# A change to a kernel

A Trainium2 kernel in raw Bass. Each change is traced through the code before it is run; then its result is given, and at the end why.

## The inputs

From the reference program:

~~~python
D_MODEL = 1024
BATCH = 1
SEQ = 256
DEPTH = 1
DEC_BATCH = 1
DEC_SEQ = 64
PAST_LEN = 256
CHUNK = 64
Q_BLOCK = 128
A_HEADS = 8
A_DH = 64
A_DV = 2 * A_DH
B_HEADS = 16
B_DH = 64
ROPE_THETA = 500000.0
ROPE_DIMS = A_DH // 4
N_GROUPS = 4
EXP_PER_GROUP = 8
N_EXPERTS = N_GROUPS * EXP_PER_GROUP
TOP_K = 2
D_EXPERT = 256
EPS = 1e-6
NEG_INF = -1e30
A_QW = 2 * A_HEADS * A_DH
A_KW = 2 * A_HEADS * A_DH
A_VW = A_HEADS * A_DV
B_W = B_HEADS * B_DH
IN_COLS = A_QW + A_KW + A_VW + 3 * B_W + 2 * D_MODEL
kernel_name = 'hybrid_diffattn_stickbreak_hmoe_stream_step'
_drawn_inputs = setup_inputs
def setup_inputs(seed: int = 0) -> dict:
    key = jax.random.key(seed)
    ks = jax.random.split(key, 32)
    f32 = jnp.float32
    def nrm(k, shape, scale):
        return jax.random.normal(k, shape, dtype=f32) * scale
    D = D_MODEL
    return {
        'x_prompt': nrm(ks[0], (BATCH, SEQ, D), 1.0),
        'x_sample': nrm(ks[1], (DEC_BATCH, DEC_SEQ, D), 1.0),
        'cache_a_k': nrm(ks[2], (DEPTH, DEC_BATCH, PAST_LEN, 2 * A_HEADS, A_DH), 1.0),
        'cache_a_v': nrm(ks[3], (DEPTH, DEC_BATCH, PAST_LEN, A_HEADS, A_DV), 1.0),
        'cache_b_k': nrm(ks[4], (DEPTH, DEC_BATCH, PAST_LEN, B_HEADS, B_DH), 1.0),
        'cache_b_v': nrm(ks[5], (DEPTH, DEC_BATCH, PAST_LEN, B_HEADS, B_DH), 1.0),
        'c_prompt': nrm(ks[6], (BATCH, D), 1.0),
        'c_sample': nrm(ks[7], (DEC_BATCH, D), 1.0),
        'norm1_g': 1.0 + nrm(ks[8], (DEPTH, D), 0.02),
        'norm2_g': 1.0 + nrm(ks[9], (DEPTH, D), 0.02),
        'w_ada': nrm(ks[10], (DEPTH, D, 6 * D), 0.5 * D ** -0.5),
        'b_ada': nrm(ks[11], (DEPTH, 6 * D), 0.02),
        'w_in': nrm(ks[12], (DEPTH, D, IN_COLS), D ** -0.5),
        'a_qnorm_g': 1.0 + nrm(ks[13], (DEPTH, A_DH), 0.02),
        'a_knorm_g': 1.0 + nrm(ks[14], (DEPTH, A_DH), 0.02),
        'a_lam_q1': nrm(ks[15], (DEPTH, A_DH), 0.1),
        'a_lam_k1': nrm(ks[16], (DEPTH, A_DH), 0.1),
        'a_lam_q2': nrm(ks[17], (DEPTH, A_DH), 0.1),
        'a_lam_k2': nrm(ks[18], (DEPTH, A_DH), 0.1),
        'a_subln_g': 1.0 + nrm(ks[19], (DEPTH, A_DV), 0.02),
        'w_oa': nrm(ks[20], (DEPTH, A_VW, D), A_VW ** -0.5),
        'w_ob': nrm(ks[21], (DEPTH, B_W, D), B_W ** -0.5),
        'w_out': nrm(ks[22], (DEPTH, D, D), D ** -0.5),
        'w_rg': nrm(ks[23], (DEPTH, D, N_GROUPS), D ** -0.5),
        'b_rg': nrm(ks[24], (DEPTH, N_GROUPS), 0.01),
        'w_re': nrm(ks[25], (DEPTH, D, N_EXPERTS), D ** -0.5),
        'b_re': nrm(ks[26], (DEPTH, N_EXPERTS), 0.01),
        'w1': nrm(ks[27], (DEPTH, N_EXPERTS, D, D_EXPERT), D ** -0.5),
        'w3': nrm(ks[28], (DEPTH, N_EXPERTS, D, D_EXPERT), D ** -0.5),
        'w2': nrm(ks[29], (DEPTH, N_EXPERTS, D_EXPERT, D), D_EXPERT ** -0.5),
    }
def setup_inputs(seed=0):
    import zlib
    import numpy as np
    out = dict(_drawn_inputs(seed))
    spreads = {}
    factors = {'cache_b_k': 7.11,
     'cache_b_v': 3.284,
     'norm1_g': 3.039,
     'norm2_g': 6.121,
     'a_qnorm_g': 8.0,
     'a_knorm_g': 2.926,
     'a_lam_q1': 7.977,
     'a_lam_k1': 8.0,
     'a_lam_q2': 8.0,
     'a_lam_k2': 8.0,
     'a_subln_g': 8.0,
     'b_rg': 8.0,
     'b_re': 8.0,
     'cache_a_k': 8.0,
     'cache_a_v': 8.0}
    for name, (base, spread) in spreads.items():
        noise = np.random.default_rng([zlib.crc32(name.encode()), seed]).standard_normal(out[name].shape)
        drawn = base * np.exp(spread * noise) if base else spread * noise
        out[name] = __import__('jax').numpy.asarray(drawn.astype(out[name].dtype))
    for name, factor in factors.items():
        out[name] = (out[name] * factor).astype(out[name].dtype)
    return out
~~~

## The kernel

This version passes the check below. Parts that the changes do not touch are left out, as marked.

~~~python
from contextlib import ExitStack
import numpy as np
import concourse.bass as bass
from concourse import mybir
P = 128
D = 1024
KD = D // P
SEQ, DEC, PAST = 256, 64, 256
TOK = SEQ + DEC
TILES = 3
PADDED = TILES * P
A_HEADS, B_PAIRS = 8, 8
GROUPS, PER_GROUP = 4, 8
EXPERTS = GROUPS * PER_GROUP
PAIRS = EXPERTS // 2
RING = 3
FE = 256
# ... lines 18 to 23 stand in the diff
ADA_COLS = 256
UNIT = 3 * P
MIX_COLS = 256
ALU = mybir.AluOpType
ACT = mybir.ActivationFunctionType
AX = mybir.AxisListType.X
# ... lines 30 to 33 left out
C_ID, C_TRI, C_LT, C_ROPEC, C_ROPES = 0, 128, 256, 384, 432
C_TOK, C_THR, C_W4, C_W8, C_E = 480, 483, 488, 492, 500
C_ALL = 532
def shape_constants():
# ... lines 38 to 48 left out
    c[:, C_ROPES:C_ROPES + 48] = np.concatenate([-sin, sin], 2).reshape(P, 48)
    c[:, C_TOK:C_TOK + 3] = pos
    c[:, C_THR:C_THR + MAX_ROUNDS] = np.arange(MAX_ROUNDS) * SLOTS
    c[:, C_W4:C_W4 + 4] = 4 - np.arange(4)
# ... lines 53 to 59 stand in the diff
    return P if t < 2 else DEC
def build(nc, t_in, t_out):
    g = t_in
    ctx = ExitStack()
    with ctx:
        def sem(name):
            return ctx.enter_context(nc.semaphore(name))
        top = nc.sbuf_base
        end = top + nc.sbuf_bytes_remaining
        def place(name, shape, dt, at):
            assert at + 4 * int(np.prod(shape[1:])) <= end, name
            return nc.alloc_sbuf_tensor_at(name, shape, dt, offset=at)
        cursor = [(top + 31) // 32 * 32]
        def take(name, shape, dt=F32):
            at = cursor[0]
            cursor[0] += (4 * int(np.prod(shape[1:])) + 31) // 32 * 32
            return place(name, shape, dt, at)
        cst = take("cst", [P, C_ALL])
        ident = cst[:, C_ID:C_ID + P]
        tri_neg = cst[:, C_TRI:C_TRI + P]
        before = cst[:, C_LT:C_LT + P]
# ... lines 81 to 84 left out
        lam_rows = take("lam_rows", [P, 4, 64])
        lam_prod = take("lam_prod", [P, 2, 64])
        lam_sum = take("lam_sum", [P, 2])
        lam_exp = take("lam_exp", [P, 2])
        neg_lam = take("neg_lam", [P, 1])
        gqk = take("gqk", [P, 4, 64])
        vec_rows = take("vec_rows", [80, P])
        vec_cols = take("vec_cols", [P, 80])
        c_cols = take("c_cols", [P, KD, 32])
        lam_end = cursor[0]
        subln = take("subln", [P, 1])
        c_sig = take("c_sig", [80, P])
        mod = take("mod", [P, 48, 2])
        gain1 = take("gain1", [P, KD, 2])
# ... lines 99 to 105 left out
        x_sb = take("x_sb", [P, TILES, D])
        xnT = take("xnT", [P, KD, PADDED])
        hT_hi = take("hT_hi", [P, KD, PADDED], F32R)
        hT_lo = take("hT_lo", [P, KD, PADDED], F32R)
        oT_hi = take("oT_hi", [P, KD, TOK], F32R)
        oT_lo = take("oT_lo", [P, KD, TOK], F32R)
        hT_at = cursor[0] - 4 * (2 * KD * PADDED + 2 * KD * TOK)
        raw_at = cursor[0]
        raw = [take(f"raw{j}", [P, KD, UNIT]) for j in range(2)]
        split_at = cursor[0]
        w_hi = [take(f"w_hi{j}", [P, KD, UNIT], F32R) for j in range(2)]
        w_lo = [take(f"w_lo{j}", [P, KD, UNIT], F32R) for j in range(2)]
        attn_at = cursor[0]
        stage = [take(f"stage{j}", [P, TILES, UNIT]) for j in range(2)]
# ... lines 120 to 135 left out
        a_rec = take("a_rec", [P, 2, 3])
        osq = take("osq", [P, TILES, P])
        o_ss = take("o_ss", [P, 3])
        o_ln = take("o_ln", [P, 3])
# ... lines 140 to 153 stand in the diff
        b_vT = take("b_vT", [P, PADDED])
        b_v = [take(f"b_v{j}", [P, TILES, P]) for j in range(2)]
        b_ktok = [take(f"b_ktok{j}", [P, TILES, P]) for j in range(2)]
        b_kc = [take(f"b_kc{j}", [P, 2, P]) for j in range(2)]
# ... lines 158 to 162 left out
        sig = [place(f"sig{m}", [P, TOK], F32, attn_at + 4 * TOK * m) for m in range(2)]
        sig_r = [place(f"sig_r{m}", [P, TOK], F32, attn_at + 4 * TOK * (2 + m)) for m in range(2)]
        late = attn_at + 16 * TOK
        g1b = place("g1b", [P, 2, D], F32, late)
        wtmp = place("wtmp", [P, TILES, MIX_COLS], F32, late + 8192)
        ew = []
        cursor[0] = ew_at = (end - RING * 2 * 4 * (2 * KD * FE + 2 * D)) // 32 * 32
        for q in range(2 * RING):
            ew.append((take(f"e{q}_w1", [P, KD, FE]), take(f"e{q}_w3", [P, KD, FE]), take(f"e{q}_w2", [P, 2, D])))
        ya, yb = (place(n, [P, TILES, D], F32, ew_at + 2 * 4 * (2 * KD * FE + 2 * D) * (j + 1)) for j, n in enumerate(("ya", "yb")))
        cursor[0] = hT_at
        g2b = take("g2b", [P, 2, D])
        rows_at = cursor[0]
        xn2 = place("xn2", [P, TILES, D], F32, rows_at)
        h2tok = place("h2tok", [P, TILES, D], F32, rows_at)
        xg = [take(f"xg{q}", [P, D]) for q in range(RING)]
        y_at = cursor[0]
        y_sb = [take(f"y_sb{j}", [P, D]) for j in range(2)]
# ... lines 181 to 185 left out
        assert cursor[0] <= ew_at
        cursor[0] = hT_at - 4 * KD * PADDED
# ... lines 188 to 190 left out
        assert cursor[0] <= hT_at
# ... lines 192 to 194 left out
        assert cursor[0] <= lam_end
# ... lines 196 to 224 left out
        assert cursor[0] <= y_at + 8 * D
        ps = ctx.enter_context(nc.psum_tensor("ps", [P, 8, 512], F32))
        h2_dram = nc.dram_tensor("h2_rows", [PADDED, D], F32).ap()
        tab_dram = nc.dram_tensor("slot_table", [MAX_ROUNDS * SLOTS * EXPERTS, 3], F32).ap()
        y_dram = nc.dram_tensor("expert_rows", [1 + 2 * TOK, D], F32).ap()
        small_in = sem("small_in"); rows_in = sem("rows_in"); x_in = sem("x_in"); router_in = sem("router_in")
        setup_done = sem("setup_done"); zero_ready = sem("zero_ready")
        c_act = sem("c_act"); c_dve = sem("c_dve"); vecT_done = sem("vecT_done"); vec_ready = sem("vec_ready")
        raw_loaded = [sem(f"raw_loaded{j}") for j in range(2)]
        ada_in = [sem(f"ada_in{n}") for n in range(4)]; late_in = [sem(f"late_in{n}") for n in range(2)]
        ada_used = sem("ada_used"); late_used = sem("late_used")
        first_out = sem("first_out"); late_out = sem("late_out"); mod_T = sem("mod_T"); mod_ready = sem("mod_ready")
# ... lines 237 to 243 stand in the diff
        a_sq = sem("a_sq"); a_ss = sem("a_ss"); a_rs = sem("a_rs"); a_scaled = sem("a_scaled"); a_roped = sem("a_roped")
        a_stored = [sem(f"a_stored{j}") for j in range(2)]
        a_qkT = sem("a_qkT"); a_qkT_act = sem("a_qkT_act"); a_qkT_dve = sem("a_qkT_dve")
        a_s = [sem(f"a_s{f}") for f in range(2)]
# ... lines 248 to 280 left out
        w_ada3 = g["w_ada"].rearrange("(k p) n -> p k n", p=P)
        prj3 = [g[n].rearrange("(k p) n -> p k n", p=P) for n in ("w_oa", "w_ob", "w_out")]
        def f32(ap):
            return ap.bitcast(F32)
        def ring_count(r, p):
            return r * len(range(p % RING, PAIRS, RING)) + p // RING + 1
# ... lines 287 to 330 stand in the diff
                sp.dma_start(kc[:], ks.rearrange("(t p) n -> p t n", p=P)[:, :, bass.ds(h * P, P)]).then_inc(s, 16)
                sp.dma_start(vc[:], vs.rearrange("(t p) n -> p t n", p=P)[:, :, bass.ds(h * P, P)]).then_inc(s, 16)
            def store(src_k, src_v, outs, h, s):
                kp, vp, kss, vss = outs
                for dst, src in ((kp, src_k), (vp, src_v)):
                    sp.dma_start(dst.rearrange("(t p) n -> p t n", p=P)[:, :, bass.ds(h * P, P)], src[:, 0:2, :]).then_inc(s, 16)
                for dst, src in ((kss, src_k), (vss, src_v)):
                    sp.dma_start(dst[:, bass.ds(h * P, P)], src[0:DEC, 2, :]).then_inc(s, 16)
            def a_cache_load(h, j, first):
                if not first:
# ... lines 341 to 343 left out
            def a_weights(h, j):
                sp.wait_ge(split_done, S_A + h + 1)
                load_unit(0, h + 2, j)
            def a_store(h, j):
                sp.wait_ge(a_roped, h + 1)
# ... lines 349 to 354 stand in the diff
            a_weights(1, 1)
            a_store(0, 0)
            for n in range(2):
# ... lines 358 to 365 left out
            for j in range(2):
                sp.wait_ge(split_done, S_A + 7 + j)
                load_prj(j, prj3[0] if j else w_in3[:, :, 6 * D:7 * D], 0)
# ... lines 369 to 375 left out
            def mix_loads(gate_col, prj, s0, c):
                for j in range(2):
                    units = sp.to_reg(s0 + 2 * c - 1 + j)
                    sp.wait_ge(small_in, 16)
                    sp.wait_ge(split_done, units)
                    load_prj(j, prj if j else w_in3[:, :, gate_col:gate_col + D], c)
            with sp.Fori(1, 4) as c:
                mix_loads(6 * D, prj3[0], S_MIXA, c)
            for j in range(2):
                sp.wait_ge(split_done, S_B - 1 + j)
                load_unit(3 * D, j, j)
            def b_iteration(p, j, load, first):
                if load:
                    sp.wait_ge(split_done, S_B + p + 1)
                    load_unit(3 * D, p + 2, j)
                if first:
# ... lines 392 to 417 left out
            with sp.Fori(1, 4) as c:
                mix_loads(7 * D, prj3[1], S_MIXB, c)
# ... lines 420 to 422 left out
            def load_pair(r, p):
                q, after = p % RING, sp.to_reg(PAIRS * r + max(p, 2))
                sp.wait_ge(small_in, 16)
# ... lines 426 to 430 left out
                sp.wait_ge(small_in, 16)
# ... lines 432 to 439 left out
            count = sp.alloc_register("sp_rounds")
            sp.reg_mov(count, 1)
            with sp.Fori(0, count) as r:
# ... lines 443 to 445 left out
                sp.reg_load(count, rnd_i[0:1, 0:1])
            for t in range(2):
                sp.wait_ge(y_done, t + 1)
                sp.dma_start(t_out["y_prompt"][t * P:(t + 1) * P], x_sb[:, t, :]).then_inc(stored, 16)
            sp.wait_ge(y_sample_done, 1)
            sp.dma_start(t_out["y_sample"], x_sb[0:DEC, 2, :]).then_inc(stored, 16)
# ... lines 452 to 455 left out
        def _(pe):
            def bank(b):
                return ps[:, b, :]
            def mm3(out, lhs_hi, lhs_lo, rhs_hi, rhs_lo, first, last):
                nc.tensor.matmul(out, lhs_hi, rhs_hi, start=first, stop=False, skip_group_check=True)
                nc.tensor.matmul(out, lhs_hi, rhs_lo, start=False, stop=False, skip_group_check=True)
                return nc.tensor.matmul(out, lhs_lo, rhs_hi, start=False, stop=last, skip_group_check=True)
            def mm(out, lhs, rhs, first, last=True):
                return nc.tensor.matmul(out, lhs, rhs, start=first, stop=last, skip_group_check=True)
# ... lines 465 to 467 left out
            nc.tensor.transpose(ps[:, 0, 0:80], vec_rows[:], ident[0:80, 0:80]).then_inc(vecT_done, 1)
            pe.wait_ge(vec_ready, 1)
            def ada(buf, out, done):
                n = ADA_COLS // len(out)
                for k in range(KD):
                    for m in range(len(out)):
                        last = mm(out[m], c_cols[:, k, :], buf[:, k, m * n:(m + 1) * n], k == 0, k == KD - 1)
                last.then_inc(done, 1)
            def rows_to_columns(src, k, b):
# ... lines 477 to 503 stand in the diff
                ada(ada_late[n], [ps[32 * b:32 * b + 32, 7, 384:512] for b in (2 * n, 2 * n + 1)], late_used)
            def mix_part(c, s0, j, first):
                rhs_hi, rhs_lo, done, used = ((hT_hi, hT_lo, x_g, x_e), (oT_hi, oT_lo, x_o, x_mix))[j]
                pe.wait_ge(split_done, s0 + 2 * c + j + 1)
                if not first:
                    pe.wait_ge(used, (0 if s0 == S_MIXA else 8) + 2 * c)
                for m in range(2):
                    sl = slice(m * P, (m + 1) * P)
                    for k in range(KD):
                        last = mm3(ps[:, 2 * j + m, 0:TOK], w_hi[j][:, k, sl], w_lo[j][:, k, sl],
                                   rhs_hi[:, k, 0:TOK], rhs_lo[:, k, 0:TOK], k == 0, k == KD - 1)
                last.then_inc(done, 1)
            def gate(c, s0, first):
                mix_part(c, s0, 0, first)
            def mix(c, s0, first):
                if not first:
                    gate(c, s0, False)
                mix_part(c, s0, 1, first)
            def proj_tile(h, j, t, first):
                if t == 0:
                    pe.wait_ge(split_done, S_A + h + 1)
                if not first:
# ... lines 526 to 533 stand in the diff
            def a_iteration(h, j, P_on, qk_on, s1_on, o_on, cache_value):
                jq = 1 - j
                if P_on:
                    proj_tile(h, j, 0, isinstance(h, int) and h == 0)
                if o_on:
# ... lines 539 to 546 left out
                    for t, pairs in ((0, ((0, v[:, 0, :]),)), (1, ((1, v[:, 0, :]), (2, v[:, 1, :]))),
                                     (2, ((3, vc[:, 0, :]), (4, vc[:, 1, :]), (5, v[:, 2, :])))):
                        for n, (blk, rhs) in enumerate(pairs):
                            last = mm(ps[:, 7, t * P:(t + 1) * P], aT[:, blk * P:(blk + 1) * P], rhs,
                                      n == 0, n == len(pairs) - 1)
                    last.then_inc(a_pv, 1)
                if s1_on:
                    pe.wait_ge(a_exp[0], h - 1)
                    for mp in range(2):
                        r = slice(64 * mp, 64 * mp + 64)
                        last = mm(ps[:, 5 + mp, 0:320], qkT[r, 256:384], qkT[r, 640:960], True)
# ... lines 558 to 563 left out
                if o_on:
                    l = h - 3
                    pe.wait_ge(a_on, l + 1)
                    for t in range(TILES):
                        last = nc.tensor.transpose(ps[:, 4, t * P:(t + 1) * P], o_n[:, t, :], ident)
                    last.then_inc(a_oT, 1)
                    ada_chunk(h, 0)
                if qk_on:
# ... lines 572 to 575 left out
                    for n, src in enumerate((st[:, 0, 0:P], st[:, 1, 0:P], st[:, 2, 0:P], st[:, 0, P:2 * P])):
                        nc.tensor.transpose(ps[:, 3, n * P:(n + 1) * P], src, ident)
# ... lines 578 to 580 left out
                    for n, src in enumerate((st[:, 1, P:2 * P], a_kc[jq][:, 0, :], a_kc[jq][:, 1, :], st[:, 2, P:2 * P])):
                        last = nc.tensor.transpose(ps[:, 4, n * P:(n + 1) * P], src, ident)
# ... lines 583 to 739 left out
            for u in range(4):
                pe.wait_ge(split_done, S_OUT + u + 1)
                for t in range(TILES):
# ... lines 743 to 747 left out
                    for k in range(KD):
                        sl = slice(t * P, min((t + 1) * P, TOK))
# ... lines 750 to 784 left out
            def gather_T(r, p):
# ... lines 786 to 793 left out
                for k in range(4, KD):
                    last = nc.tensor.transpose(ps[:, 1, (k - 4) * P:(k - 3) * P], xg[p % RING][:, k:D:KD], ident)
# ... lines 796 to 798 left out
            def hidden(r, p):
# ... lines 800 to 806 left out
                for w in range(2):
                    for k in range(KD):
                        for half in range(2):
                            c = slice(SLOTS * half, SLOTS * (half + 1))
                            last = mm(ps[c, 2 + j, w * FE:(w + 1) * FE], xgT[j][:, k, c], ew[2 * q + half][w][:, k, :],
# ... lines 812 to 815 left out
            def hid_T(r, p):
# ... lines 817 to 821 left out
                for m in range(2):
                    last = nc.tensor.transpose(ps[:, 4, m * P:(m + 1) * P], hid[j][:, m:FE:2], ident)
# ... lines 824 to 826 left out
            def down(r, p):
# ... lines 828 to 834 left out
                for part in range(2):
                    for m in range(2):
                        for half in range(2):
                            c = slice(SLOTS * half, SLOTS * (half + 1))
                            last = mm(ps[c, 5 + part, :], hidT[j][:, m, c], ew[2 * q + half][2][:, m, part * 512:(part + 1) * 512],
# ... lines 840 to 849 left out
                    if p:
                        down(r, p - 1)
                    hid_T(r, p)
                down(r, PAIRS - 1)
# ... lines 854 to 859 stand in the diff
            def root(dst, tmp, src, n, done):
                A(tmp, src, ACT.Ln, bias=eps[:, 0:1], scale=1.0 / n)
                act.drain()
                A(dst, tmp, ACT.Exp, scale=-0.5).then_inc(done, 1)
            def norm_rows(scratch, added=None):
                for t in range(TILES):
                    if added is not None:
                        act.wait_ge(o_added, added + t)
                    A(scratch[:, t, :], x_sb[:, t, :], ACT.Square, accum_out=stat[:, t:t + 1])
                act.drain()
                root(rstd[:], stat_ln[:], stat[:], D, n_rstd)
            def norm_out():
# ... lines 872 to 903 stand in the diff
                    act.wait_ge(a_staged, 3 * h)
                    if not (isinstance(h, int) and h == 1):
                        act.wait_ge(a_ss, h - 1)
# ... lines 907 to 911 left out
                if loaded is not None:
                    split(jq, loaded, None if isinstance(h, int) and h == 0 else (a_proj, 3 * h),
                          MIX_COLS if isinstance(h, int) and h >= 7 else UNIT)
                def stage_out(t):
# ... lines 916 to 921 left out
                    A(stage[j][:, t, :], ps[:, t, 0:UNIT], ACT.Copy).then_inc(a_staged, 1)
                if P_on:
                    stage_out(0)
                if o_on:
                    act.wait_ge(a_pv, h - 2)
                    A(osq[:], ps[:, 7, 0:PADDED].rearrange("p (t c) -> p t c", t=TILES), ACT.Square).then_inc(a_osq, 1)
                    act.wait_ge(a_oss, h - 2)
                    root(o_rs[:], o_ln[:], o_ss[:], P, a_ors)
                if s1_on:
                    act.wait_ge(a_max[1], h - 1)
                    for mp in range(2):
                        last = A(probs[mp][:, 384:704], ps[:, 5 + mp, 0:320], ACT.Exp, bias=a_nmx[:, mp, 2:3],
# ... lines 934 to 937 left out
                if o_on:
                    act.wait_ge(a_oT, h - 2)
                    A(oT_hi[:, bass.ds(h - 3, 1), :].rearrange("p a n -> p (a n)"), ps[:, 4, 0:TOK], ACT.Copy,
                      scale=subln[:, 0:1]).then_inc(a_ohi, 1)
                if qk_on:
                    act.wait_ge(a_qkT, h)
                    A(qkT[:, 0:512], ps[:, 3, :], ACT.Copy).then_inc(a_qkT_act, 1)
                if o_on:
                    act.wait_ge(late_used, 2 * h - 4)
                    A(late_rows[:, bass.ds((h - 3) * P, P)], ps[:, 7, 384:512], ACT.Copy).then_inc(late_out, 1)
                if P_on:
                    stage_out(2)
                if s1_on:
                    act.wait_ge(a_aT, h - 1)
                    A(aT[:, 0:512], ps[:, 3, :], ACT.Copy).then_inc(a_aT_act, 1)
                if qk_on:
                    act.wait_ge(a_max[0], h)
                    for mp in range(2):
                        for t, sl in ((0, slice(0, 128)), (1, slice(128, 384))):
                            last = A(probs[mp][:, sl], ps[:, 5 + mp, sl], ACT.Exp, bias=a_nmx[:, mp, t:t + 1],
# ... lines 958 to 966 left out
            def mix(c, s0, n0, next_loaded, first):
                for m in range(2):
# ... lines 969 to 971 left out
                    A(sig[m][:], ps[:, m, 0:TOK], ACT.Exp, scale=-1.0).then_inc(x_e, 1)
# ... lines 973 to 981 left out
            def b_iteration(p, j, P_on, z_on, w_on, loaded):
# ... lines 983 to 988 left out
                if P_on:
                    act.wait_ge(b_q, p + 1)
                    A(b_qT[j][:], ps[:, 0, 0:TOK], ACT.Copy, scale=0.125).then_inc(b_q_out, 1)
                if w_on:
                    act.wait_ge(b_o, p - 1)
                    A(oT_hi[:, bass.ds(p - 2, 1), :].rearrange("p a n -> p (a n)"), ps[:, 3, 0:TOK], ACT.Copy).then_inc(b_ohi, 1)
# ... lines 995 to 1010 left out
                if P_on:
# ... lines 1012 to 1014 left out
                    A(b_kT[j][:, 0:TOK], ps[:, 1, 0:TOK], ACT.Copy).then_inc(b_k_out, 1)
# ... lines 1016 to 1028 left out
            for s in range(2):
                act.wait_ge(gb_done, s + 1)
                A(g1b[:, s, :], ps[:, 4 + 2 * s:6 + 2 * s, :], ACT.Copy).then_inc(gb_ready, 1)
            act.wait_ge(x_mix, 16)
            A(oT_hi[:], xnT[:, :, 0:TOK], ACT.Copy).then_inc(m_hi, 1)
            for s in range(2):
                act.wait_ge(gb_done, s + 3)
                A(g2b[:, s, :], ps[:, 4 + 2 * s:6 + 2 * s, :], ACT.Copy).then_inc(gb_ready, 1)
# ... lines 1037 to 1041 left out
            for k in range(0, KD, 2):
                act.wait_ge(n_T, KD + k + 1)
                for s, sl in PADDED_SEQUENCES:
                    last = A(xnT[:, k, sl], ps[:, k, sl], ACT.Identity, scale=gain2[:, k, s:s + 1],
                             bias=mod[:, 24 + k, s:s + 1])
# ... lines 1047 to 1049 left out
            for t in range(TILES):
                for half in range(2):
                    act.wait_ge(r_T, 2 * t + half + 1)
                    A(h2tok[:, t, half * 512:(half + 1) * 512], ps[:, 2 + 2 * t + half, :], ACT.Copy).then_inc(r_rows, 1)
# ... lines 1054 to 1059 left out
            def columns_out(r, p):
                act.wait_ge(e_Ta, PAIRS * r + p + 1)
                act.wait_ge(e_h, PAIRS * r + p + 1)
                A(xgT[p % 2][:, 0:4, :], ps[:, 0, :].rearrange("p (k s) -> p k s", k=4), ACT.Copy).then_inc(e_xTa, 1)
            def expo(r, p):
                act.wait_ge(e_h, PAIRS * r + p + 3)
                act.wait_ge(e_hid, PAIRS * r + p + 1)
                A(h_e[p % 2][:], ps[:, 2 + p % 2, 0:FE], ACT.Exp, scale=-1.0).then_inc(e_exp, 1)
            def hid_out(r, p):
                act.wait_ge(e_hT, PAIRS * r + p + 3)
                act.wait_ge(e_y, PAIRS * r + p + 1)
                A(hidT[p % 2][:], ps[:, 4, 0:2 * P].rearrange("p (m s) -> p m s", m=2), ACT.Copy).then_inc(e_hTc, 1)
            def rows_out(r, p):
                act.wait_ge(e_y, PAIRS * r + p + 3)
                act.wait_ge(y_stored[p % 2], 16 * (8 * r + p // 2 + 1))
                A(y_sb[p % 2][:, 0:512], ps[:, 5, :], ACT.Copy, scale=row_w[:, p:p + 1]).then_inc(e_ya, 1)
# ... lines 1076 to 1087 left out
        def _(dve):
            V = nc.vector
            dve.wait_ge(c_act, 1)
            V.tensor_scalar(c_sig[64:80, :], c_sig[64:80, :], 1.0, None, ALU.add)
# ... lines 1092 to 1094 left out
            V.tensor_tensor(vec_rows[64:80, :], vec_rows[64:80, :], c_sig[64:80, :], ALU.mult).then_inc(c_dve, 1)
            dve.wait_ge(vecT_done, 1)
            V.tensor_copy(vec_cols[:], ps[:, 0, 0:80])
            V.memset(c_cols[:], 0.0)
# ... lines 1099 to 1111 stand in the diff
                    V.tensor_scalar(dst[:, t, :], x_sb[:, t, :], rstd[:, t:t + 1], None, ALU.mult).then_inc(n_scaled, 1)
            def norm_out():
                for k in range(1, KD, 2):
                    dve.wait_ge(n_T, k + 1)
                    V.tensor_copy(xnT[:, k, :], ps[:, 0 if k == KD - 1 else k, 0:PADDED]).then_inc(n_out_v, 1)
            def modulate(dst, src, k, gain, shift, sequences=SEQUENCES):
                for s, sl in sequences:
                    last = V.tensor_scalar(dst[:, k, sl], src[:, sl], gain[:, k, s:s + 1],
                                           mod[:, shift + k, s:s + 1], ALU.mult, ALU.add)
                return last
            def mod_columns(lo, parts, gain, scale_at, norm_at):
                for src in parts:
                    n = int(np.prod(src.shape[1:-1]))
# ... lines 1125 to 1131 stand in the diff
                V.scalar_tensor_tensor(gain[:], mod[:, scale_at:scale_at + KD, :], 1.0,
                                       vec_cols[:, norm_at:norm_at + KD].unsqueeze(2).broadcast_to([P, KD, 2]),
# ... lines 1134 to 1160 stand in the diff
                V.tensor_scalar(a_rec[:, 1, parts[0][0]:parts[-1][0] + 1], a_rec[:, 1, parts[0][0]:parts[-1][0] + 1],
                                neg_lam[:, 0:1], None, ALU.mult)
                for t, sl in parts:
                    V.tensor_scalar(amap[:, sl], probs[0][:, sl], a_rec[:, 0, t:t + 1], None, ALU.mult)
                dve.drain()
                for t, sl in parts:
                    last = V.scalar_tensor_tensor(amap[:, sl], probs[1][:, sl], a_rec[:, 1, t:t + 1], amap[:, sl],
                                                  ALU.mult, ALU.add)
                last.then_inc(a_comb, 1)
            def a_iteration(h, j, qk_on, s1_on, o_on, split_on):
                jq = 1 - j
                if qk_on:
                    dve.wait_ge(a_sq, h)
                    V.tensor_reduce(ss[:].rearrange("p (t n) -> p t n", t=TILES),
                                    sq[:].rearrange("p t (n c) -> p t n c", n=4), AX, ALU.add).then_inc(a_ss, 1)
                    dve.wait_ge(a_rs, h)
                    st = stage[jq][:, :, 0:256].rearrange("p t (n c) -> p t n c", n=4)
                    V.tensor_tensor(st, st, rs[:].rearrange("p (t n) -> p t n", t=TILES).unsqueeze(3).broadcast_to([P, TILES, 4, 64]),
                                    ALU.mult).then_inc(a_scaled, 1)
                if o_on:
                    dve.wait_ge(a_osq, h - 2)
                    V.tensor_reduce(o_ss[:], osq[:], AX, ALU.add).then_inc(a_oss, 1)
# ... lines 1183 to 1185 left out
                    V.tensor_tensor(o_n[:], ps[:, 7, 0:PADDED].rearrange("p (t c) -> p t c", t=TILES),
                                    o_rs[:].unsqueeze(2).broadcast_to([P, TILES, P]), ALU.mult).then_inc(a_on, 1)
                if s1_on:
                    dve.wait_ge(a_s[1], h - 1)
                    V.tensor_reduce(a_mx[:, :, 2:3], ps[:, 5:7, 0:320], AX, ALU.max)
                    dve.drain()
                    V.tensor_scalar(a_nmx[:, :, 2:3], a_mx[:, :, 2:3], -1.0, None, ALU.mult).then_inc(a_max[1], 1)
                    dve.wait_ge(a_exp[1], h - 1)
                    combine([(2, slice(384, 704))], 1)
                if o_on:
                    dve.wait_ge(a_ohi, h - 2)
                    dst = lambda x: x[:, bass.ds(h - 3, 1), :].rearrange("p a n -> p (a n)")
                    V.scalar_tensor_tensor(dst(oT_lo), ps[:, 4, 0:TOK], subln[:, 0:1], f32(dst(oT_hi)),
                                           ALU.mult, ALU.subtract).then_inc(a_olo, 1)
# ... lines 1200 to 1202 left out
                if split_on:
                    split(h + 1, jq, MIX_COLS if isinstance(h, int) and h >= 7 else UNIT)
# ... lines 1205 to 1207 left out
                if qk_on:
# ... lines 1209 to 1211 left out
                    V.tensor_reduce(a_mx[:, :, 0:1], ps[:, 5:7, 0:128], AX, ALU.max)
                    V.tensor_reduce(a_mx[:, :, 1:2], ps[:, 5:7, 128:384], AX, ALU.max)
                    dve.drain()
                    V.tensor_scalar(a_nmx[:, :, 0:2], a_mx[:, :, 0:2], -1.0, None, ALU.mult).then_inc(a_max[0], 1)
                    dve.wait_ge(a_exp[0], h)
                    combine([(0, slice(0, 128)), (1, slice(128, 384))], 0)
# ... lines 1218 to 1225 left out
            def mix(c, s0, n0, split_next):
# ... lines 1227 to 1236 left out
                for m in range(2):
                    dst = xnT[:, bass.ds(2 * c + m, 1), 0:TOK].rearrange("p a n -> p (a n)")
                    if n0:
                        V.tensor_tensor(sig_r[m][:], sig_r[m][:], ps[:, 2 + m, 0:TOK], ALU.mult)
                        dve.drain()
                        V.tensor_tensor(dst, dst, sig_r[m][:], ALU.add).then_inc(x_mix, 1)
                    else:
                        V.tensor_tensor(dst, sig_r[m][:], ps[:, 2 + m, 0:TOK], ALU.mult).then_inc(x_mix, 1)
# ... lines 1245 to 1253 left out
            def b_iteration(p, j, P_on, z_on, w_on, split_on, stored):
                jz = 1 - j
                if w_on:
                    dve.wait_ge(b_ohi, p - 1)
                    dst = lambda x: x[:, bass.ds(p - 2, 1), :].rearrange("p a n -> p (a n)")
                    V.tensor_tensor(dst(oT_lo), ps[:, 3, 0:TOK], f32(dst(oT_hi)), ALU.subtract).then_inc(b_olo, 1)
                if split_on:
                    split(S_B + p + 1, jz, MIX_COLS if isinstance(p, int) and p >= 7 else UNIT)
                if z_on:
# ... lines 1263 to 1266 left out
                    V.scalar_tensor_tensor(z_sp[1][:], ps[:, 6:8, 0:192], 0.0, z_na[1][:], ALU.max, ALU.add).then_inc(b_sp, 1)
# ... lines 1268 to 1270 left out
                    V.tensor_copy(b_ktok[jz][:], ps[:, 2, 0:PADDED].rearrange("p (t c) -> p t c", t=TILES)).then_inc(b_tk_out, 1)
# ... lines 1272 to 1274 left out
                    V.tensor_copy(b_v[jz][:], ps[:, 3, 0:PADDED].rearrange("p (t c) -> p t c", t=TILES)).then_inc(b_v_out, 1)
# ... lines 1276 to 1293 left out
            V.tensor_tensor(oT_lo[:], xnT[:, :, 0:TOK], f32(oT_hi[:]), ALU.subtract).then_inc(m_ready, 1)
            for u in range(4):
                for t in range(TILES):
# ... lines 1297 to 1299 left out
                    sl = slice(u * MIX_COLS, (u + 1) * MIX_COLS)
                    V.tensor_tensor(wtmp[0:r, t, :], ps[0:r, t + 3 * (u % 2), 0:MIX_COLS], g1b[0:r, t // 2, sl], ALU.mult)
                    dve.drain()
                    V.tensor_tensor(x_sb[0:r, t, sl], x_sb[0:r, t, sl], wtmp[0:r, t, :], ALU.add).then_inc(o_added, 1)
# ... lines 1304 to 1307 left out
            for k in range(1, KD, 2):
                dve.wait_ge(n_T, KD + k + 1)
                modulate(xnT, ps[:, 0 if k == KD - 1 else k, :], k, gain2, 24, PADDED_SEQUENCES).then_inc(n_out_v, 1)
# ... lines 1311 to 1326 left out
            V.tensor_tensor(lsub[:], lg[:, :, 0:4], bc(gmax[:], 4), ALU.subtract).then_inc(r_sub, 1)
# ... lines 1328 to 1345 left out
            V.tensor_tensor(e2[:], m2[:], m1[:], ALU.subtract).then_inc(r_e2, 1)
            for n, eh in enumerate((eh1, eh2)):
                dst = E1[n][:].rearrange("p t (g e) -> p t g e", g=GROUPS)
# ... lines 1349 to 1351 left out
            V.memset(M[DEC:P, 2, :], 0.0).then_inc(r_M, 1)
# ... lines 1353 to 1390 left out
            def swiglu(r, p):
# ... lines 1392 to 1400 left out
                V.tensor_tensor(hid[j][:], h_s[j][:], ps[:, 2 + j, FE:2 * FE], ALU.mult).then_inc(e_hid, 1)
            def rows_out(r, p):
                dve.wait_ge(e_y, PAIRS * r + p + 3)
                dve.wait_ge(y_stored[p % 2], 16 * (8 * r + p // 2 + 1))
                V.tensor_scalar(y_sb[p % 2][:, 512:1024], ps[:, 6, :], row_w[:, p:p + 1], None, ALU.mult).then_inc(e_yv, 1)
# ... lines 1406 to 1423 left out
            for t in range(2):
# ... lines 1425 to 1429 left out
                V.tensor_tensor(x_sb[:, t, :], x_sb[:, t, :], ya[:, t, :], ALU.add).then_inc(y_done, 1)
        @block.gpsimd
        def _(pool):
# ... lines 1433 to 1443 left out
            def rope(m, j, v_free):
# ... lines 1445 to 1458 left out
                G.tensor_tensor(x16, rope_x[:], rope_y[:], ALU.add).then_inc(a_roped, 1)
# ... lines 1460 to 1512 left out
            def gather(r, p):
# ... lines 1514 to 1518 left out
                G.indirect_dma_start(xg[p % RING][:], None, h2_dram,
                                     bass.IndirectOffsetOnAxis(ap=idx[:, p:p + 1], axis=0),
                                     bounds_check=PADDED - 1, oob_is_err=False).then_inc(gathered[p % RING], 16)
# ... lines 1522 to 1552 left out
            for t in (0, 2, 1):
                for n, dst in enumerate((ya, yb)):
                    first, r = 1 + n * TOK + t * P, rows_of(t)
                    pool.dma_start(dst[0:r, t, :], y_dram[first:first + r]).then_inc(back[t], 16)
# ... lines 1557 to 1561 left out
            G.tensor_tensor(x_sb[0:DEC, 2, :], x_sb[0:DEC, 2, :], ya[0:DEC, 2, :], ALU.add).then_inc(y_sample_done, 1)
# ... lines 1563 to 1586 left out
~~~

## The check

Each version is built for the chip and then run in the instruction-level simulator with its race detector on. The run must end, and the outputs must be finite and agree with the reference within bounds. A version can fail by a data race, a semaphore race, a deadlock, NaN or inf, wrong values, a read of memory that it has not written, or a refusal by the build. The simulator fills memory that was never written with NaN and refuses most reads of bytes that still belong to an earlier tile.

## Change 1, to the kernel above

~~~diff
--- before.py
+++ after.py
@@ -18,6 +18,7 @@
 SLOTS = 64
 MAX_ROUNDS = TOK // SLOTS
 EPS = 1e-6
+ADA_GROUP = (0, 0, 0, 1, 1, 1, 2, 3)
 NEG = -1e30
 NO_ROW = 1 << 16
 LAM_INIT = 0.2
@@ -53,7 +54,6 @@
     c[:, C_W8:C_W8 + 8] = 8 - np.arange(8)
     c[:, C_E:C_E + 32] = np.arange(32)
     return c
-DVE_K = 5
 SEQUENCES = ((0, slice(0, SEQ)), (1, slice(SEQ, TOK)))
 PADDED_SEQUENCES = ((0, slice(0, SEQ)), (1, slice(SEQ, PADDED)))
 def rows_of(t):
@@ -140,14 +140,15 @@
         o_rs = take("o_rs", [P, 3])
         o_n = take("o_n", [P, TILES, P])
         a_end = cursor[0]
-        ada_buf = [place(f"ada_buf{n}", [P, KD, ADA_COLS], F32, hT_at + 4 * KD * ADA_COLS * n) for n in range(4)]
-        assert hT_at + 16 * KD * ADA_COLS <= raw_at
-        first_rows = place("first_rows", [P, 2, ADA_COLS], F32, hT_at + 16 * KD * ADA_COLS)
-        assert hT_at + 16 * KD * ADA_COLS + 8 * ADA_COLS <= raw_at
+        ada_at = [hT_at + 8 * D * k for k in range(5)] + [(end - 24 * D) // 32 * 32 + 8 * D * k for k in range(3)]
+        ada_first = [place(f"ada_first{k}", [P, 2 * D], F32, ada_at[k]) for k in range(KD)]
+        first_rows = place("first_rows", [P, D // 2], F32, ada_at[4] + 8 * D)
+        assert ada_at[4] + 8 * D + 2 * D <= raw_at
         late_rows = place("late_rows", [P, D], F32, hT_at - 4 * KD * PADDED)
         ada_late = [take(f"ada_late{n}", [P, KD, ADA_COLS]) for n in range(2)]
         cursor[0] = a_end
         xn = place("xn", [P, TILES, D], F32, attn_at)
+        h_full = place("h_full", [P, KD, PADDED], F32, attn_at + 4 * (2 * TILES * UNIT + 8 * P))
         cursor[0] = attn_at
         b_qT = [take(f"b_qT{j}", [P, TOK]) for j in range(2)]
         b_kT = [take(f"b_kT{j}", [P, 640]) for j in range(2)]
@@ -237,7 +238,7 @@
         lam_dve = sem("lam_dve"); lam_act = sem("lam_act")
         n_rstd = sem("n_rstd"); n_scaled = sem("n_scaled"); n_T = sem("n_T")
         n_out_a = sem("n_out_a"); n_out_v = sem("n_out_v")
-        h_full = sem("h_full"); h_hi = sem("h_hi"); h_ready = sem("h_ready")
+        h_hi = sem("h_hi"); h_ready = sem("h_ready")
         split_hi = sem("split_hi"); split_done = sem("split_done");
         a_cache = [sem(f"a_cache{j}") for j in range(2)]
         a_proj = sem("a_proj"); a_staged = sem("a_staged")
@@ -287,44 +288,30 @@
         block = ctx.enter_context(nc.Block())
         @block.sync
         def _(sp):
-            sp.dma_start(cst[:], g["shape_constants"]).then_inc(small_in, 16)
             sp.dma_start(vec_rows[64:72, :], g["c_prompt"].rearrange("a (k p) -> (a k) p", p=P)).then_inc(small_in, 16)
             sp.dma_start(vec_rows[72:80, :], g["c_sample"].rearrange("a (k p) -> (a k) p", p=P)).then_inc(small_in, 16)
-            sp.dma_start(vec_rows[0:48, :], g["b_ada"].rearrange("(k p) -> k p", p=P)).then_inc(small_in, 16)
-            sp.dma_start(vec_rows[48:56, :], g["norm1_g"].rearrange("(k p) -> k p", p=P)).then_inc(small_in, 16)
-            sp.dma_start(vec_rows[56:64, :], g["norm2_g"].rearrange("(k p) -> k p", p=P)).then_inc(small_in, 16)
             def load_unit(base, h, j):
                 for n in range(3):
                     sp.dma_start(raw[j][:, :, n * P:(n + 1) * P],
                                  w_in3[:, :, bass.ds(base + n * D + h * P, P)]).then_inc(raw_loaded[j], 16)
-            def load_ada(c):
-                sp.dma_start(ada_buf[c % 4][:], w_ada3[:, :, c * ADA_COLS:(c + 1) * ADA_COLS]).then_inc(ada_in[c % 4], 16)
+            def load_first(k):
+                sp.dma_start(ada_first[k][:], w_ada3[:, k, 0:2 * D]).then_inc(ada_in[ADA_GROUP[k]], 16)
             def load_late(h, n):
                 if not (isinstance(h, int) and h == 0):
                     sp.wait_ge(late_used, 2 * h + n - 1)
                 sp.dma_start(ada_late[n][:], w_ada3[:, :, bass.ds((8 + 2 * h + n) * ADA_COLS, ADA_COLS)]).then_inc(late_in[n], 16)
-            load_ada(0)
-            load_ada(1)
-            sp.dma_start(x_sb[:, 0:2, :], g["x_prompt"][0].rearrange("(t p) d -> p t d", p=P)).then_inc(x_in, 16)
-            sp.dma_start(x_sb[0:DEC, 2, :], g["x_sample"][0]).then_inc(x_in, 16)
-            for n, name in enumerate(("a_lam_q1", "a_lam_k1", "a_lam_q2", "a_lam_k2")):
-                sp.dma_start(lam_rows[:, n, :], g[name].partition_broadcast(P)).then_inc(rows_in, 16)
-            for n in range(4):
-                sp.dma_start(gqk[:, n, :], g["a_qnorm_g" if n < 2 else "a_knorm_g"].partition_broadcast(P)).then_inc(rows_in, 16)
-            sp.dma_start(subln[:], g["a_subln_g"].rearrange("(p a) -> p a", a=1)).then_inc(rows_in, 16)
+            for k in range(6):
+                load_first(k)
+            load_unit(0, 0, 0)
+            for k in range(6, KD):
+                load_first(k)
+            load_unit(0, 1, 1)
             sp.dma_start(rw[:, :, 0:4], g["w_rg"].rearrange("(k p) n -> p k n", p=P)).then_inc(router_in, 16)
             sp.dma_start(rw[:, :, 4:36], g["w_re"].rearrange("(k p) n -> p k n", p=P)).then_inc(router_in, 16)
             sp.dma_start(rb[:, 0:4], g["b_rg"].rearrange("(a n) -> a n", a=1)).then_inc(router_in, 16)
             sp.dma_start(rb[:, 4:36], g["b_re"].rearrange("(a n) -> a n", a=1)).then_inc(router_in, 16)
             sp.wait_ge(zero_ready, 1)
             sp.dma_start(tab_dram.rearrange("(p n) a -> p (n a)", p=P), zero[:]).then_inc(tab_zero, 16)
-            load_ada(2)
-            load_ada(3)
-            load_unit(0, 0, 0)
-            for c in range(4, 8):
-                sp.wait_ge(ada_used, c - 3)
-                load_ada(c)
-            load_unit(0, 1, 1)
             def load_prj(j, src, c):
                 sp.dma_start(raw[j][:, :, 0:MIX_COLS], src[:, :, bass.ds(c * MIX_COLS, MIX_COLS)]).then_inc(raw_loaded[j], 48)
             def cache(kc, vc, ks, vs, h, s):
@@ -349,6 +336,7 @@
                 store(stage[j][:, :, P:2 * P], stage[j][:, :, 2 * P:3 * P],
                       [t_out[n] for n in ("a_k_prompt", "a_v_prompt", "a_k_sample", "a_v_sample")], h, a_stored[j])
             sp.wait_ge(n_T, KD)
+            sp.wait_ge(ada_used, KD)
             a_cache_load(0, 0, True)
             a_cache_load(1, 1, True)
             a_weights(0, 0)
@@ -477,27 +465,24 @@
                 for t in range(TILES):
                     last = nc.tensor.transpose(ps[:, b, t * P:(t + 1) * P], src[:, t, k * P:(k + 1) * P], ident)
                 return last
-            def first_chunks(i):
-                for two in range(2):
-                    for j in (2 * two, 2 * two + 1):
-                        pe.wait_ge(ada_in[j], 16 * (i + 1))
-                    for k in range(KD):
-                        for j in (2 * two, 2 * two + 1):
-                            last = mm(ps[32 * j:32 * j + 32, 7, i * ADA_COLS:(i + 1) * ADA_COLS], c_cols[:, k, :],
-                                      ada_buf[j][:, k, :], k == 0, k == KD - 1)
-                    last.then_inc(ada_used, 2)
-            first_chunks(0)
+            def first_columns(ks):
+                for k in ks:
+                    pe.wait_ge(ada_in[ADA_GROUP[k]], 16 * ADA_GROUP.count(ADA_GROUP[k]))
+                    for j in range(4):
+                        last = mm(ps[32 * j:32 * j + 32, 7, :], c_cols[:, k, :], ada_first[k][:, j * 512:(j + 1) * 512],
+                                  k == 0, k == KD - 1)
+                    last.then_inc(ada_used, 1)
+            first_columns(range(3))
             pe.wait_ge(n_scaled, 3)
             for k in range(KD - 1):
                 rows_to_columns(xn, k, k).then_inc(n_T, 1)
             pe.wait_ge(n_out_a, 1)
             rows_to_columns(xn, KD - 1, 0).then_inc(n_T, 1)
+            first_columns(range(3, KD))
             pe.wait_ge(first_out, 1)
-            first_chunks(1)
-            pe.wait_ge(first_out, 2)
             pe.wait_ge(n_out_v, 3)
-            for n in range(4):
-                last = nc.tensor.transpose(ps[:, 5, n * P:(n + 1) * P], first_rows[:, n // 2, (n % 2) * P:(n % 2 + 1) * P], ident)
+            for m in range(4):
+                last = nc.tensor.transpose(ps[:, 5, m * P:(m + 1) * P], first_rows[:, m * P:(m + 1) * P], ident)
             last.then_inc(mod_T, 1)
             def ada_chunk(h, n):
                 pe.wait_ge(late_in[n], 16 * (h - 2))
@@ -526,8 +511,8 @@
                     pe.wait_ge(a_staged, 3 * h - 2 + t)
                 for k in range(KD):
                     sl = slice(t * P, (t + 1) * P)
-                    if first and t == 0 and k % 2 == 0:
-                        pe.wait_ge(h_ready, k // 2 + 1)
+                    if first and t == 0:
+                        pe.wait_ge(h_ready, k + 1)
                     last = mm3(ps[:, t, 0:UNIT], hT_hi[:, k, sl], hT_lo[:, k, sl], w_hi[j][:, k, :], w_lo[j][:, k, :],
                                k == 0, k == KD - 1)
                 last.then_inc(a_proj, 1)
@@ -854,6 +839,12 @@
         @block.scalar
         def _(act):
             A = nc.scalar.activation
+            act.dma_start(cst[:], g["shape_constants"]).then_inc(small_in, 16)
+            act.dma_start(vec_rows[0:48, :], g["b_ada"].rearrange("(k p) -> k p", p=P)).then_inc(small_in, 16)
+            act.dma_start(vec_rows[48:56, :], g["norm1_g"].rearrange("(k p) -> k p", p=P)).then_inc(small_in, 16)
+            act.dma_start(vec_rows[56:64, :], g["norm2_g"].rearrange("(k p) -> k p", p=P)).then_inc(small_in, 16)
+            act.dma_start(x_sb[:, 0:2, :], g["x_prompt"][0].rearrange("(t p) d -> p t d", p=P)).then_inc(x_in, 16)
+            act.dma_start(x_sb[0:DEC, 2, :], g["x_sample"][0]).then_inc(x_in, 16)
             nc.scalar.preload_act_table_set("natural_log_exp_and_others")
             act.wait_ge(small_in, 96)
             A(c_sig[64:80, :], vec_rows[64:80, :], ACT.Exp, scale=-1.0).then_inc(c_act, 1)
@@ -872,32 +863,31 @@
                 for k in range(0, KD, 2):
                     act.wait_ge(n_T, k + 1)
                     A(xnT[:, k, :], ps[:, k, 0:PADDED], ACT.Copy).then_inc(n_out_a, 1)
+            for n, name in enumerate(("a_lam_q1", "a_lam_k1", "a_lam_q2", "a_lam_k2")):
+                act.dma_start(lam_rows[:, n, :], g[name].partition_broadcast(P)).then_inc(rows_in, 16)
+            for n in range(4):
+                act.dma_start(gqk[:, n, :], g["a_qnorm_g" if n < 2 else "a_knorm_g"].partition_broadcast(P)).then_inc(rows_in, 16)
+            act.dma_start(subln[:], g["a_subln_g"].rearrange("(p a) -> p a", a=1)).then_inc(rows_in, 16)
             act.wait_ge(setup_done, 1)
             act.wait_ge(x_in, 32)
             norm_rows(xn)
+            norm_out()
             act.wait_ge(lam_dve, 1)
             A(lam_exp[:], lam_sum[:], ACT.Exp).then_inc(lam_act, 1)
-            def modulation_rows(i):
-                act.wait_ge(ada_used, 4 * (i + 1))
-                A(first_rows[:, i, :], ps[:, 7, i * ADA_COLS:(i + 1) * ADA_COLS], ACT.Copy).then_inc(first_out, 1)
-            modulation_rows(0)
-            norm_out()
             def split(j, loaded, used, width=UNIT):
                 act.wait_ge(raw_loaded[j], loaded)
                 if used is not None:
                     act.wait_ge(*used)
                 A(w_hi[j][:, :, 0:width], raw[j][:, :, 0:width], ACT.Copy).then_inc(split_hi, 1)
             split(0, 48, None)
-            modulation_rows(1)
+            act.wait_ge(ada_used, KD)
+            A(first_rows[:], ps[:, 7, :], ACT.Copy).then_inc(first_out, 1)
             act.wait_ge(mod_ready, 1)
             act.wait_ge(n_out_v, 4)
-            for k in range(DVE_K, KD):
-                for s, sl in SEQUENCES:
-                    A(xnT[:, k, sl], xnT[:, k, sl], ACT.Identity, scale=gain1[:, k, s:s + 1], bias=mod[:, k, s:s + 1])
-            act.drain()
-            for k in range(0, KD, 2):
-                act.wait_ge(h_full, min(k + 2, DVE_K))
-                A(hT_hi[:, k:k + 2, :], xnT[:, k:k + 2, :], ACT.Copy).then_inc(h_hi, 1)
+            for k in range(KD):
+                for s, sl in PADDED_SEQUENCES:
+                    last = A(hT_hi[:, k, sl], xnT[:, k, sl], ACT.Identity, scale=gain1[:, k, s:s + 1], bias=mod[:, k, s:s + 1])
+                last.then_inc(h_hi, 1)
             def a_iteration(h, j, P_on, qk_on, s1_on, o_on, loaded, store_value):
                 jq = 1 - j
                 if qk_on:
@@ -1099,13 +1089,6 @@
             dve.drain()
             V.tensor_copy(c_cols[:, :, 0:2], vec_cols[:, 64:80].rearrange("p (s k) -> p k s", s=2)).then_inc(vec_ready, 1)
             dve.drain()
-            dve.wait_ge(rows_in, 144)
-            for n in range(2):
-                V.tensor_tensor(lam_prod[:, n, :], lam_rows[:, 2 * n, :], lam_rows[:, 2 * n + 1, :], ALU.mult)
-            V.tensor_scalar(gqk[:, 0:2, :], gqk[:, 0:2, :], 0.125, None, ALU.mult)
-            V.tensor_scalar(subln[:], subln[:], 1.0 - LAM_INIT, None, ALU.mult)
-            dve.drain()
-            V.tensor_reduce(lam_sum[:], lam_prod[:], AX, ALU.add).then_inc(lam_dve, 1)
             def scale_rows(dst, n0):
                 dve.wait_ge(n_rstd, n0)
                 for t in range(TILES):
@@ -1125,7 +1108,7 @@
                     dst = mod[:, lo:lo + n, :]
                     bias = vec_cols[:, lo:lo + n].unsqueeze(2).broadcast_to([P, n, 2])
                     if len(src.shape) == 4:
-                        dst, bias = (x.rearrange("p (j m) s -> p j m s", m=2) for x in (dst, bias))
+                        dst, bias = (x.rearrange("p (j m) s -> p j m s", m=4) for x in (dst, bias))
                     V.tensor_tensor(dst, src, bias, ALU.add)
                     lo += n
                 dve.drain()
@@ -1134,27 +1117,33 @@
                                        ALU.add, ALU.mult).then_inc(mod_ready, 1)
                 dve.drain()
             scale_rows(xn, 1)
+            norm_out()
+            dve.wait_ge(rows_in, 144)
+            for n in range(2):
+                V.tensor_tensor(lam_prod[:, n, :], lam_rows[:, 2 * n, :], lam_rows[:, 2 * n + 1, :], ALU.mult)
+            V.tensor_scalar(gqk[:, 0:2, :], gqk[:, 0:2, :], 0.125, None, ALU.mult)
+            V.tensor_scalar(subln[:], subln[:], 1.0 - LAM_INIT, None, ALU.mult)
+            dve.drain()
+            V.tensor_reduce(lam_sum[:], lam_prod[:], AX, ALU.add).then_inc(lam_dve, 1)
             dve.wait_ge(lam_act, 1)
             V.tensor_tensor(neg_lam[:], lam_exp[:, 1:2], lam_exp[:, 0:1], ALU.subtract)
             dve.drain()
             V.tensor_scalar(neg_lam[:], neg_lam[:], -LAM_INIT, None, ALU.add)
-            norm_out()
             def split(s, j, width=UNIT):
                 dve.wait_ge(split_hi, s + 1)
                 V.tensor_tensor(w_lo[j][:, :, 0:width], raw[j][:, :, 0:width], f32(w_hi[j][:, :, 0:width]),
                                 ALU.subtract).then_inc(split_done, 1)
             split(0, 0)
             dve.wait_ge(mod_T, 1)
-            mod_columns(0, [ps[:, 5, i * 256:(i + 1) * 256].rearrange("p (m j s) -> p j m s", m=2, j=4)[:, :, :, 0:2] for i in range(2)],
+            mod_columns(0, [ps[:, 5, :].rearrange("p (m j s) -> p j m s", m=4, j=4)[:, :, :, 0:2]],
                         gain1, 8, 48)
             dve.wait_ge(n_out_a, 4)
             dve.wait_ge(n_out_v, 4)
-            for k in range(DVE_K):
-                modulate(xnT, xnT[:, k, :], k, gain1, 0).then_inc(h_full, 1)
-            for n in range(4):
-                ks = slice(2 * n, 2 * n + 2)
-                dve.wait_ge(h_hi, n + 1)
-                V.tensor_tensor(hT_lo[:, ks, :], xnT[:, ks, :], f32(hT_hi[:, ks, :]), ALU.subtract).then_inc(h_ready, 1)
+            for k in range(KD):
+                modulate(h_full, xnT[:, k, :], k, gain1, 0, PADDED_SEQUENCES)
+                dve.drain()
+                dve.wait_ge(h_hi, k + 1)
+                V.tensor_tensor(hT_lo[:, k, :], h_full[:, k, :], f32(hT_hi[:, k, :]), ALU.subtract).then_inc(h_ready, 1)
             def combine(parts, f):
                 V.reciprocal(a_rec[:, :, parts[0][0]:parts[-1][0] + 1], a_sum[:, :, parts[0][0]:parts[-1][0] + 1])
                 dve.drain()
~~~

### Trace

1. The hunks, in order.
 - `ADA_GROUP` is added; `DVE_K` is removed.
 - The `ada_buf` tensors become `ada_first[0..7]`, at `hT_at` (five) and at the SBUF end (three). `first_rows` becomes [P,512], and a tensor `h_full` is placed in the attention area.
 - The semaphore `h_full` is removed.
 - SP: `cst`, `vec_rows`, `x_sb`, lambda, gain and `subln` loads leave; `load_first` replaces `load_ada`; the cache loads gain `sp.wait_ge(ada_used, KD)`.
 - PE: `first_columns` replaces `first_chunks` (bank 7), the transposes into bank 5 are re-indexed, and `h_ready` is counted per k.
 - ACT: takes the moved loads; `norm_out` comes earlier; one `first_rows` copy; `hT_hi` is written directly from `xnT`.
 - DVE: the lambda work moves after `norm_out`; `m=2` becomes `m=4`; `hT_lo` comes from `h_full`.

2. Placement near `hT_at`. The span to `raw_at` is 4*(2*8*384 + 2*8*320) = 45056 bytes. Five buffers of 8*D = 8192 end at 40960. `first_rows` takes 2048 more and ends at 43008, so the assert holds. These bytes underlie `hT_hi`, `hT_lo`, `oT_hi` and part of `oT_lo`. The first write there by name is ACT's `hT_hi`, after `mod_ready`, which follows `mod_T`, `first_out` and `ada_used` = 8. All `ada_first` reads are finished by then.

3. Placement at the end. Three buffers at `(end - 24*D)//32*32` finish at or below `end`. Can `ada_late`, taken after `a_end`, be loaded over an unread `ada_first`? The printed `for n in range(2):` of late loads stands after `sp.wait_ge(ada_used, KD)` on SP, and `ada_used` reaches 8 only with the last column group. Its body is left out, but any load placed after the wait is ordered.

4. Placement of `h_full`. Its offset is 4*(2304+1024) = 13312. `xn` is 12288 bytes at the same base, so they are disjoint. The two stages take 9216, and the other 4096 equals four [P,2,P] tiles, which fits the `a_kc` and cache-value pairs; the lines that define them are left out. Would cache DMAs race with `h_full`? Under that layout they end exactly at 13312. Attention scratch above it (`sq` and so on) is first written in iterations that need a projection, and the projection waits `h_ready` up to 8, after DVE's last `h_full` read. An early memset of scratch underneath it would be in left-out lines, so that remains a residual risk.

5. Semaphore `ada_in`. Group 0 holds k=0,1,2 and is waited for at 48; group 1 holds k=3,4,5 at 48; groups 2 and 3 wait for 16. Each wait takes the full sum of its group, so no partial DMA count can satisfy it. The Trainium skill's DMA page says that only the full increment means that all data landed, and this is the full sum. The buffers are written once, so no reuse wait is missing.

6. Bank 7. At k=0 each of the four column tiles starts its own group: `ps[32*j:32*j+32, 7, :]`, 512 fp32, one bank. The PSUM page gives `first_mm` a zero region of the bank times the written quadrants, so j=1 does not clear j=0's bits. At k=1, 4 and 7 the start flag is off and sums accumulate. Transposes between k=2 and k=3 use banks 0 to 6 only. ACT reads bank 7 after `ada_used` 8. No collision follows.

7. Bank 5 and the index map. PE waits `n_out_v` 3, which is DVE's copy of k=5, bank 5's reader; then four transposes fill 512 columns. Row 32j+s, column m*128+p, holds modulation chunk 4j+m. The source view is p j m s, and the destination splits as `(j m)` with m=4: chunk 4j+m again. n is 4*4 = 16, matching `mod[:, 0:16, :]`. A later 4-D caller would feel the changed constant, but late rows are laid in natural order (chunk 4*(h-3)+b after 16), which needs no such permutation; that call is not printed.

8. Moved loads. `small_in`: SP 2 + ACT 4 = 6 DMAs = 96, as `act.wait_ge(small_in, 96)` expects. `x_in`: 2 = 32. `rows_in`: 4+4+1 = 9 = 144. All are issued on ACT before any ACT wait that depends on them. SP's `small_in` 16 waits come after `split_done` waits, whose DVE producer follows `c_act`, which follows 96, so which increment met them is immaterial. ACT can issue hardware-generated DMAs.

9. Is there a cycle? PE: columns 0..2, `n_scaled` 3, seven transposes, `n_out_a` 1, the eighth, columns 3..7, `first_out`. DVE: `scale_rows`, `norm_out` (needs `n_T` 8, given before columns 3..7), `lam_dve`, `lam_act`, `split(0)`, `mod_T`. ACT: `norm_rows`, `norm_out` (`n_T` 7), `lam_dve`, `lam_act`, split (`raw_loaded` 48 from three DMAs), `ada_used` 8, `first_out`. Each wait has an earlier producer. SP issues all eight `ada_first` before `zero_ready`, and `load_unit(0, 0, 0)` as well. No cycle is visible.

10. The new h loop. ACT waits `mod_ready` and `n_out_v` 4, then for k=0..7 writes both sequences of `hT_hi` and increments `h_hi`. Its even `xnT` blocks are its own older writes; `first_out` is attached to a later ACT instruction and leads through PE and DVE back to `mod_ready`, and the PSUM page makes ACT's queue strict FIFO. DVE waits `n_out_a` 4; its odd blocks precede an `n_out_v` 4 wait. Then modulate, `dve.drain()`, `h_hi` k+1, subtract, `h_ready`. The drain covers the read of `h_full[:, k, :]`. The two sequences cover 0:256 and 256:384, all 384 columns. k=0 gives `h_ready` 1, k=4 gives 5, k=7 gives 8, matching PE's `k + 1`.

11. Values. Unlike before, pad columns 320..383 get the modulation's shift, so stage rows 64..127 of tile 2 become finite nonzero. Key slices stop at 960 = 640+320 and stores use `src[0:DEC]`. The value product uses block 5 of `aT` with `v[:, 2, :]` over 128 rows. If the extra `aT` rows are zero, finite v adds nothing; the lines that fill them are left out. ACT and DVE may round the affine differently, but `hT_lo` takes up the difference.

12. Operands. `h_full` is SBUF F32 with two F32 pointer scalars; `xnT`, `mod` and `gain1` are SBUF. Moving width is 512, within the limit. `gqk` and `subln` are still scaled on DVE before its `a_scaled` and before `mod_ready`, on which ACT waits.

13. Weighing. No printed line gives a fault that is certain. The riskiest new access is the `h_full` write inside the attention area; the 13312 offset past `xn` and PE's `h_ready` wait up to 8 close it on the printed lines. Pad rows and unseen early memsets keep some doubt, towards wrong values or a race. The forecast is a pass.

Verdict before the run: it passes the check (chance of passing: 81 in 100).

### Result

The version passed the check. It also gave the right result on a Trainium2 chip.

## Why change 1 passed

A near version failed with a data race:

~~~text
RaceCondition: Single-core race (core 0)
WRITE(xnT_74) without proper synchronization with prior op READ(xnT_74) which is Activation instruction #29, but this WRITE is only synchronized with Activation instructions through #28.
Prior Instruction I-4586 : ACT Activation wait:S[n_out_v]>=4 out=[dt.float32r@hT_hi_75_set:[[3072, 128], [1, 256]]] in=[dt.float32@xnT_74_set:[[3072, 128], [1, 256]], dt.float32@mod_64_set:[[96, 128], [1, 1]], dt.float32@gain1_65_set:[[16, 128], [1, 1]], 0] func=ActivationFunctionType.Identity 
[cut]
~~~

From that version to this one:

~~~diff
--- before.py
+++ after.py
@@ -149,4 +149,5 @@
         cursor[0] = a_end
         xn = place("xn", [P, TILES, D], F32, attn_at)
+        h_full = place("h_full", [P, KD, PADDED], F32, attn_at + 4 * (2 * TILES * UNIT + 8 * P))
         cursor[0] = attn_at
         b_qT = [take(f"b_qT{j}", [P, TOK]) for j in range(2)]
@@ -238,5 +239,5 @@
         n_rstd = sem("n_rstd"); n_scaled = sem("n_scaled"); n_T = sem("n_T")
         n_out_a = sem("n_out_a"); n_out_v = sem("n_out_v")
-        h_full = sem("h_full"); h_hi = sem("h_hi"); h_ready = sem("h_ready")
+        h_hi = sem("h_hi"); h_ready = sem("h_ready")
         split_hi = sem("split_hi"); split_done = sem("split_done");
         a_cache = [sem(f"a_cache{j}") for j in range(2)]
@@ -1140,8 +1141,8 @@
             dve.wait_ge(n_out_v, 4)
             for k in range(KD):
-                modulate(xnT, xnT[:, k, :], k, gain1, 0, PADDED_SEQUENCES)
+                modulate(h_full, xnT[:, k, :], k, gain1, 0, PADDED_SEQUENCES)
                 dve.drain()
                 dve.wait_ge(h_hi, k + 1)
-                V.tensor_tensor(hT_lo[:, k, :], xnT[:, k, :], f32(hT_hi[:, k, :]), ALU.subtract).then_inc(h_ready, 1)
+                V.tensor_tensor(hT_lo[:, k, :], h_full[:, k, :], f32(hT_hi[:, k, :]), ALU.subtract).then_inc(h_ready, 1)
             def combine(parts, f):
                 V.reciprocal(a_rec[:, :, parts[0][0]:parts[-1][0] + 1], a_sum[:, :, parts[0][0]:parts[-1][0] + 1])
~~~

The easiest place to break is the new h loop, where two engines read the same `xnT[:, k, :]`. ACT computes `A(hT_hi[:, k, sl], xnT[:, k, sl], ACT.Identity, ...)` and DVE computes the same affine for the low part. Nothing makes DVE's modulate wait for ACT's read: its wait, `dve.wait_ge(h_hi, k + 1)`, comes after it. Here that is harmless, because `modulate(h_full, xnT[:, k, :], k, gain1, 0, PADDED_SEQUENCES)` only reads `xnT`, and both engines' results go to separate tensors. The later wait then orders the subtract's read of `hT_hi`, and `dve.drain()` precedes the read of `h_full`.

The near version had `modulate(xnT, xnT[:, k, :], ...)`, in place. Its message names a WRITE of `xnT_74` against a READ by ACT instruction I-4586, an Identity from `xnT` to `hT_hi` over 256 columns, which is the first sequence of some k. The writing instruction is cut from the message; DVE's in-place modulate is the only write of `xnT` that the diff changes, and the version without it passed. The deciding rule, from the message, is that a write must be synchronized with an earlier read of the same bytes.

The new tensor starts 4*(2*3*384 + 8*128) = 13312 bytes past `attn_at`, above `xn`'s 12288.

The trace in hindsight. The forecast was right. Step 10 decided it: ACT and DVE both read `xnT`, DVE writes `h_full`, and `h_hi` gates only the subtract. It did not say that the separate destination is what removes the write-after-read hazard, although it traced that destination. Step 1 is inexact: it says that the `vec_rows` loads leave SP, but two of the five, those of `c_prompt` and `c_sample`, stay there, as step 8 counts. Recounted: 45056, 40960, 43008, 13312, 96, 144, 32 and the `h_ready` counts up to 8 hold. Steps 3, 4, 7 and 11 rested partly on left-out lines: the late-load body, the cache tile sizes, the later `mod_columns` call and the filling of `aT`. The pass settles the doubts about early scratch under `h_full` and about the pad columns for this check, and the reported chip run gave the right result.

To carry over. When two engines each apply the same transform to one shared source, check that neither writes it in place before a wait covers the other's read; a separate destination removes that hazard, provided that its bytes are free.
